# Transformer block with recurrence, several attention forms and adaptive modulation

A Trainium2 kernel in Tile, and a series of changes to it. Each change is traced through the code, then its result is given.

The kernel emits one long program in which weight groups stream through SBUF as high and low F32R halves and accumulate in PSUM tiles tagged `acc`. Side work such as `gemv`, `hgrn_head`, `compress` and `nsa_head` is written as Python generators that `spawn` queues and that are interleaved with the weight groups by an estimated clock. These tasks borrow PSUM through `get`, which creates a fresh tile of tag `s0`, `s1`, `s2` or `d0` with one slot each, and give it back with `rel`. TensorE does matmuls and transposes, ScalarE the table functions, VectorE the elementwise work, and `nc.sync` the loads. The keys in `done` order the emission, and the framework derives slots and semaphores from the accesses to each tile.

## The inputs

The reference program's inputs, by name, type and shape:

~~~text
x: float32 [1, 256, 2048]
w_in: float32 [1, 2048, 11264]
b_gate: float32 [1, 4096]
norm_mix: float32 [1, 2048]
norm_ffn: float32 [1, 2048]
hgrn_lb_logits: float32 [2, 1024]
hgrn_out_gain: float32 [1, 1024]
q_gain: float32 [1, 128]
k_gain: float32 [1, 128]
rel_bias: float32 [1, 8, 191]
w_proj_a: float32 [1, 1024, 2048]
w_proj_b: float32 [1, 1024, 2048]
w_out: float32 [1, 2048, 2048]
w_ffn_in: float32 [1, 2048, 11264]
w_ffn_out: float32 [1, 5632, 2048]
c_2: float32 [1, 2048]
w_ada_2: float32 [1, 2048, 12288]
b_ada_2: float32 [1, 12288]
pre_norm_mix_2: float32 [1, 2048]
post_norm_mix_2: float32 [1, 2048]
w_in_2: float32 [1, 2048, 5656]
cmp_k_pos_2: float32 [1, 32, 128]
cmp_k_w1_2: float32 [1, 4096, 128]
cmp_k_w2_2: float32 [1, 128, 128]
cmp_v_pos_2: float32 [1, 32, 128]
cmp_v_w1_2: float32 [1, 4096, 128]
cmp_v_w2_2: float32 [1, 128, 128]
w_o_2: float32 [1, 2048, 2048]
pre_norm_ffn_2: float32 [1, 2048]
post_norm_ffn_2: float32 [1, 2048]
w_up_2: float32 [1, 2048, 8192]
w_down_2: float32 [1, 8192, 2048]
~~~

## The kernel

This version passes the check below. Parts that the changes do not touch are left out, as marked.

~~~python
from contextlib import ExitStack
import numpy as np
import concourse.bacc as bacc
import concourse.bass as bass
from concourse import mybir
from concourse.bass_utils import run_bass_kernel_spmd
from concourse.tile import TileContext
F32 = mybir.dt.float32
F32R = mybir.dt.float32r
U8 = mybir.dt.uint8
AF = mybir.ActivationFunctionType
OP = mybir.AluOpType
AX = mybir.AxisListType
PSUM = bass.MemoryType.PSUM
T = 256
D = 2048
DFF = 5632
DFF2 = 8192
EPS = 1e-6
NEG = -1.0e30
SCALE = 128 ** -0.5
LN_SET = "natural_log_exp_and_others"
SETS = {AF.Sigmoid: "sigmoid_and_others", AF.Exp: LN_SET, AF.Ln: LN_SET}
COLS = {}
# ... lines 25 to 31 left out
NCOLS = _n
ROWS = {"w_in": D, "w_proj_a": 1024, "w_proj_b": 1024, "w_out": D, "w_ffn_in": D, "w_ffn_out": DFF, "w_ada": D,
        "w_in_2": D, "w_o": D, "w_up": D, "w_down": DFF2}
LAG5, LAG7, LAG8 = 14, 14, 8
LEVELS = (64, 32, 16, 8, 4, 2, 1)
def shape_constants():
# ... lines 38 to 49 left out
    lv = {m: level(m) for m in LEVELS}
    lmat = np.concatenate([lv[64], lv[32], lv[16], lv[8], dn, lv[4], lv[2], lv[1], up], axis=1)
    tri = np.zeros((128, 256), np.float32)
    tri[:, 128:] = np.where(t[None, :] <= t[:, None], 0.0, NEG)
# ... lines 54 to 63 left out
    si2 = np.concatenate([-si, si], 1).reshape(2, 128, 128).transpose(1, 0, 2).reshape(128, 256)
    cst = np.concatenate([ident, lmat, tri, cm.reshape(128, 32), co2, si2], axis=1).astype(np.float32)
    masks = []
    for m in LEVELS:
# ... lines 68 to 71 left out
class Group:
    def __init__(self, w, quads, c0, n, lhs, evac, need=None, lag=2, pre=None, name=""):
        self.w, self.quads, self.c0, self.n = w, list(quads), c0, n
        self.lhs, self.evac, self.need, self.lag, self.pre = lhs, evac, need, lag, pre
        self.chunks = [4 * q + j for q in self.quads for j in range(4)]
        self.acc = {}
        self.name = name
class Task:
    def __init__(self, gen, prio, kind):
        self.gen, self.prio, self.kind, self.ready, self.eng = gen, prio, kind, 0.0, None
class Prog:
    NRAW = 6
    NRING = 5
    LA_AT = {-2: 0, -1: 2, 0: 4}
    MARGIN = 0.2
    NEAR = 0.2
    SLACK = {-2: 99.0, -1: 99.0, 0: 4.0, 1: 3.0, 2: 3.5}
    def __init__(self, tc, ins, out, dbg=None, stop=99):
        self.tc, self.nc, self.ins, self.out, self.dbg, self.stop = tc, tc.nc, ins, out, dbg or {}, stop
        self.clk = {"pe": 0.0, "at": 0.0, "dv": 0.0, "sp": 0.0, "dma": 0.0}
        self.now = 0.0
        self.wr, self.rd, self.turn, self.place, self.bank = {}, {}, {}, {}, {}
        self.cur = 0.0
        self.set = None
        self.tasks = []
        self.queue = []
        self.done = set()
        self.hooks = []
        self.limits = {}
        self.items = []
        self.pairs = []
        self.p = [0, 0]
    @staticmethod
    def width(ap):
        n = 1
        for s in ap.shape[1:]:
            n *= s
        return n
    def slot(self, t, pool, tag, bufs):
        k = (id(pool), tag)
        self.turn[k] = n = self.turn.get(k, -1) + 1
        self.place[t.tensor.name if hasattr(t, "tensor") else t.name] = (k, n % bufs)
    def spans(self, ap):
        name = ap.tensor.name
        lo = hi = ap.offset
        for st, n in list(ap.ap)[1:]:
# ... lines 118 to 131 left out
    def busy(self, k, n):
        return max([0.0] + [d[(k, n), i][0] for d in (self.rd, self.wr) for i in range(8) if ((k, n), i) in d])
    def op(self, eng, dur, outs, ins):
        t = max(self.clk[eng], self.ready_at(ins, eng))
        ks = [k for ap in outs for k in self.spans(ap)]
        for ap in ins:
            if self.in_psum(ap):
                p = self.place[ap.tensor.name]
                w = self.bank.get(p)
                if w and w[1] != eng:
                    t = max(t, w[0] + self.LAT)
        for k in ks:
            for d in (self.wr, self.rd):
                w = d.get(k)
                if w and w[1] != eng:
                    t = max(t, w[0] + self.LAT)
        end = t + dur
        self.clk[eng] = end
        for ap in ins:
            if self.in_psum(ap):
                self.bank[self.place[ap.tensor.name]] = (end + self.TAIL[eng], eng)
            for k in self.spans(ap):
                r = self.rd.get(k)
                if not r or r[0] < end:
                    self.rd[k] = (end, eng)
        done = end + self.TAIL[eng]
        for k in ks:
            self.wr[k] = (done, eng)
        self.cur = max(self.cur, done + self.LAT)
        if self.log is not None:
            self.log[eng].append((t, end, outs[0].tensor.name, ins))
    LAT = 0.06
    TAIL = {"pe": 0.1, "at": 0.1, "dv": 0.05, "dma": 1.5}
    log = None
    @property
    def pe(self):
        return max(self.clk["pe"], self.now)
    @property
    def at(self):
        return self.clk["at"]
    @property
    def dv(self):
        return self.clk["dv"]
    def act(self, out, in_, func=AF.Copy, tset=None, **kw):
        want = tset or SETS.get(func)
        if want and want != self.set:
            self.nc.scalar.preload_act_table_set(want)
            self.set = want
            self.clk["at"] += 1.3
        extra = [v for v in kw.values() if not isinstance(v, (int, float))]
        acc = [kw["accum_out"]] if "accum_out" in kw else []
        fixed = (0.051 if self.in_psum(in_) else 0.094) + 0.093 * len(extra)
        self.op("at", self.width(in_) / 1200.0 + fixed, [out] + acc, [in_] + extra)
        self.nc.scalar.activation(out=out, in_=in_, func=func, **kw)
    @staticmethod
    def in_psum(ap):
        return ap.tensor.name[0] in "asd" and ap.tensor.name.split("_")[0] in ("acc", "s0", "s1", "s2", "d0")
    def vec(self, out, ins, rate=960.0, scalars=()):
        ext = [a for a in scalars if a is not None and not isinstance(a, (int, float))]
        self.op("dv", self.width(out) / rate + 0.068 + 0.062 * len(ext), [out], list(ins) + ext)
    def tt(self, out, a, b, op):
        self.vec(out, (a, b))
        self.nc.vector.tensor_tensor(out=out, in0=a, in1=b, op=op)
    def stt(self, out, a, s, b, op0, op1):
        self.vec(out, (a, b), scalars=(s,))
        self.nc.vector.scalar_tensor_tensor(out=out, in0=a, scalar=s, in1=b, op0=op0, op1=op1)
    def ts(self, out, a, s1, op0, s2=None, op1=None):
        self.vec(out, (a,), 960.0 if self.in_psum(a) else 1920.0, (s1, s2))
        kw = {"op1": op1} if op1 is not None else {}
        self.nc.vector.tensor_scalar(out=out, in0=a, scalar1=s1, scalar2=s2, op0=op0, **kw)
    def ttmax(self, out, a, b, acc):
        self.op("dv", self.width(out) / 960.0 + 0.07, [out, acc], [a, b])
        self.nc.vector.tensor_tensor_reduce(
            out=out, in0=a, in1=b, scale=1.0, scalar=-3.0e38, op0=OP.add, op1=OP.max, accum_out=acc)
    def ttsum(self, out, a, b, acc):
        self.op("dv", self.width(out) / 960.0 + 0.07, [out, acc], [a, b])
        self.nc.vector.tensor_tensor_reduce(
            out=out, in0=a, in1=b, scale=1.0, scalar=0.0, op0=OP.mult, op1=OP.add, accum_out=acc)
    def recip(self, out, a):
        self.vec(out, (a,), 160.0)
        self.nc.vector.reciprocal(out=out, in_=a)
    def vcopy(self, out, a):
        self.vec(out, (a,))
        self.nc.vector.tensor_copy(out=out, in_=a)
    def fill(self, out, v):
        self.vec(out, ())
        self.nc.vector.memset(out, v)
    def cpred(self, out, mask, data):
        self.vec(out, (mask, data))
        self.nc.vector.copy_predicated(out, mask, data)
    def mm(self, out, lhsT, rhs, start=True, stop=True):
        n = self.width(out)
        if lhsT.dtype == F32R:
            c = max(n + 6, 257 if n > 128 else 511)
        else:
            c = max(4 * n + 12, 1022 if n < 96 and self.width(lhsT) > 64 else 500)
        self.op("pe", c / 2400.0, [out], [lhsT, rhs])
        self.nc.tensor.matmul(out, lhsT, rhs, start=start, stop=stop)
    def tr(self, out, in_):
        p = in_.shape[0]
        self.op("pe", 0.11, [out], [in_, self.ident])
        self.nc.tensor.transpose(out, in_, self.ident[:p, :p])
    def dma(self, out, in_):
        n = self.width(out) * out.shape[0] * 4
        ks = self.spans(out)
        t = max(self.clk["sp"], self.now, self.ready_at([in_], "sp"))
        for k in ks:
            for d in (self.wr, self.rd):
                t = max(t, d.get(k, (0.0,))[0] + self.LAT)
        self.clk["sp"] = t + 0.475
        t = max(self.clk["dma"], t + 1.1)
        self.clk["dma"] = end = t + n / 360e3
        for k in ks:
            self.wr[k] = (end + 1.5, "dma")
        self.cur = max(self.cur, end + 1.5)
        if self.log is not None:
            self.log["dma"].append((t, end, out.tensor.name, [in_]))
        self.nc.sync.dma_start(out=out, in_=in_)
    def spawn(self, gen, prio=1, kind=None):
        t = Task(gen, prio, kind)
        t.ready = self.cur
        self.queue.append(t)
# ... lines 254 to 275 left out
    def due(self, t):
        if t.eng:
            return max(t.ready, self.clk[t.eng] - self.NEAR)
        return max(t.ready, max(self.at, self.dv) - self.SLACK[t.prio])
    def hook(self, cond, act):
        self.hooks.append((cond, act))
    def poll(self):
        for h in list(self.hooks):
            if h[0]():
                self.hooks.remove(h)
                h[1]()
# ... lines 287 to 306 left out
    def get(self, kind="s"):
        while True:
            if not self.free[kind]:
                yield "wait"
                continue
            i = min(self.free[kind], key=lambda i: self.busy((id(self.psum), f"{kind}{i}"), 0))
            late = self.busy((id(self.psum), f"{kind}{i}"), 0) - self.pe
            if late <= 0.05:
                break
            yield late
        self.free[kind].remove(i)
        shape = [128, 512] if kind == "s" else [128, 2, 512]
        self.uid += 1
        t = self.psum.tile(shape, F32, tag=f"{kind}{i}", name=f"{kind}{i}_{self.uid}", bufs=1)
        self.slot(t, self.psum, f"{kind}{i}", 1)
        return t, (kind, i)
    def rel(self, k):
        self.free[k[0]].append(k[1])
    def raw_get(self):
        i = self.raw_free.pop(0)
        self.uid += 1
        return self.tile(self.rawp, [128, 1024], f"raw{i}"), i
# ... lines 329 to 345 left out
    def halves(pi, *tiles):
        return [tiles] if pi else [[t[:, j:j + 1] for t in tiles] for j in range(2)]
    def block(self, w, k0, c0, n):
        a = self.ins[w]
        return type(a)(a.tensor, a.offset + ROWS[w] * c0 + k0 * n, [[2 * n, 128], [n, 2], [1, n]])
    def split_ahead(self):
        while self.next_pair < len(self.pairs):
# ... lines 353 to 370 left out
            else:
                h = self.tile(pool, [128, 2, 512], f"wh{j}", dtype=F32R)[:, :, :g.n]
                l = self.tile(pool, [128, 2, 512], f"wl{j}", dtype=F32R)[:, :, :g.n]
# ... lines 374 to 380 left out
    def lend_h(self, end):
        self.ring_free = [("h", 0), ("h", 1)] + [s for s in self.ring_free if s[0] != "h"]
        self.h_until = self.items[end - 1][3] + 1
    def add_ring(self, pool, n):
        for j in range(n):
            self.ring_free.append((pool, j))
        self.retired.discard(id(pool))
    def retire_ring(self, pool, n, then):
        self.retired.add(id(pool))
        self.hook(lambda: sum(1 for s in self.ring_free if s[0] is pool) == n, lambda: (
            [self.ring_free.remove(s) for s in list(self.ring_free) if s[0] is pool], then()))
    def emit(self, tb):
        g, i, kc, pi, w = self.items[self.p[tb]]
        if i == 0:
            self.uid += 1
            g.acc[tb] = self.tile(self.psum, [128, 512], "acc", 3)
# ... lines 397 to 469 left out
    def rstd_of(self, r, ss, n):
        for _ in self.rstd_steps(r, ss, n):
            pass
# ... lines 473 to 490 left out
    def tile(self, pool, shape, tag, bufs=1, dtype=F32):
        self.uid += 1
        t = pool.tile(list(shape), dtype, tag=tag, name=f"{tag}_{self.uid}", bufs=bufs)
        self.slot(t, pool, tag, bufs)
        return t
    def pool(self, name, side):
        self.uid += 1
        g = self.tc.tile_pool(name=f"{name}{self.uid}", bufs=1, side=side, reuse_waits="tile")
        p = g.__enter__()
        return p, (lambda: g.__exit__(None, None, None))
    def col(self, name, j=0, n=1):
        o, w = COLS[name]
        return self.cols[:, o + j:o + j + n]
    def dump(self, name, ap, sl=None):
        if name in self.dbg:
            d = self.dbg[name]
            self.dma(d if sl is None else sl(d), ap)
    def build(self):
# ... lines 509 to 517 left out
        base = es.enter_context(tc.tile_pool(name="base", bufs=1, side="left"))
        self.base = base
        self.rawp = es.enter_context(tc.tile_pool(name="rawp", bufs=1, side="left"))
        ringp = es.enter_context(tc.tile_pool(name="ringp", bufs=1, side="left"))
        self.psum = es.enter_context(tc.tile_pool(name="psum", bufs=1, space=PSUM))
        self.raw_free = list(range(self.NRAW))
        self.ring_free = [(ringp, j) for j in range(self.NRING)]
        self.free = {"s": [0, 1, 2], "d": [0]}
        self.limits = {"hg": 2, "at": 2, "ns": 2, "mo": 2, "gemv": 1}
        self.ident = base.tile([128, 128], F32, name="ident")
        self.cols = base.tile([128, NCOLS], F32, name="colsv")
        self.modc = base.tile([128, 96], F32, name="modc")
        self.stat = base.tile([128, 64], F32, name="stat")
        self.cs = base.tile([128, 16], F32, name="csilu")
        self.gemv_pace = 4.5
        self.phase1()
        es.close()
    def phase1(self):
        nc, ins = self.nc, self.ins
        pad, close_pad = self.pool("pad", "right")
        self.tile(pad, [128, 24], "pad")
        self.es.callback(close_pad)
        xp, close_x = self.pool("xt", "right")
        yp, close_y = self.pool("yt", "right")
        atp, close_at = self.pool("attn", "right")
        hgp, close_hg = self.pool("hgrn", "right")
        xh = self.tile(xp, [128, 16, T], "xh", dtype=F32R)
        xl = self.tile(xp, [128, 16, T], "xl", dtype=F32R)
        yh = self.tile(yp, [128, 16, T], "yh", dtype=F32R)
        yl = self.tile(yp, [128, 16, T], "yl", dtype=F32R)
        self.x1 = dict(xh=xh, xl=xl, yh=yh, yl=yl)
        lmat = self.tile(hgp, [128, 9 * 128], "lmat", dtype=F32R)
        masks = self.tile(hgp, [128, 8 * 128], "masks", dtype=U8)
        gqk = self.stat[:, 0:1]
        rstd = self.stat[:, 2:4]
        self.rstd1 = rstd
        xs = {}
# ... lines 555 to 560 left out
        def xsplit(k):
            v, s = xs[k // 4]
            g = self.col("norm_mix", k)
            self.act(xh[:, k], v[:, k % 4], AF.Copy, scale=g)
            self.stt(xl[:, k], v[:, k % 4], g, xh[:, k].bitcast(F32), OP.mult, OP.subtract)
            self.done.add(("x", k))
# ... lines 567 to 641 left out
        def lhs(tb, k):
            return xh[:, k, tb * 128:(tb + 1) * 128], xl[:, k, tb * 128:(tb + 1) * 128]
        def need0(tb, k):
            return ("x", k)
        groups = []
        def G(c0, evac, **kw):
            groups.append(Group(w, q16, c0, 512, lhs, evac, **kw))
        for s in range(2):
# ... lines 650 to 667 left out
        P = {}
        def open2():
# ... lines 670 to 675 left out
            P["mh"] = self.tile(P["m"], [128, 16, T], "mh", dtype=F32R)
            P["ml"] = self.tile(P["m"], [128, 16, T], "ml", dtype=F32R)
# ... lines 678 to 681 left out
        def bg_row(half, j):
            row = self.tile(P["e"], [128, 512], "bg", 1)
            gate["row"] = row
            bg = ins["b_gate"]
            self.dma(row, type(bg)(bg.tensor, bg.offset + half * D + 512 * j, [[0, 128], [1, 512]]))
        def ev_gate(half, j):
            def ev(tb, ps):
                t = self.tile(P["e"], [128, 512], f"g{half}{tb}")
# ... lines 690 to 695 left out
        def ev_pa(j):
            def ev(tb, ps):
                t = gate[0, tb]
                self.tt(t, ps, t, OP.mult)
            return ev
        def ev_pb(j):
            def ev(tb, ps):
                m, t = gate[0, tb], gate[1, tb]
                self.tt(t, ps, t, OP.mult)
                self.tt(m, m, t, OP.add)
                self.spawn(self.to_split(m, P["mh"], P["ml"], 4 * j, tb, ("m", j, tb)), 0)
            return ev
        def lhs_y(o):
            def f(tb, k):
                sl = slice(tb * 128, (tb + 1) * 128)
                return yh[:, o + k, sl], yl[:, o + k, sl]
            return f
# ... lines 713 to 719 left out
        def lhs_m(tb, k):
            sl = slice(tb * 128, (tb + 1) * 128)
            return P["mh"][:, k, sl], P["ml"][:, k, sl]
        def open3():
# ... lines 724 to 727 left out
            self.xr = self.tile(P["x"], [128, 2, D], "xr")
            self.hh = self.tile(P["h"], [128, 2, 16, 128], "hh", dtype=F32R)
            self.hl = self.tile(P["h"], [128, 2, 16, 128], "hl", dtype=F32R)
# ... lines 731 to 735 left out
        def post3(tb, j):
# ... lines 737 to 740 left out
            jk = self.tile(P["e"], [128, 512], "bg", 1)
# ... lines 742 to 772 left out
        NEXT = 2
        def open4():
# ... lines 775 to 777 left out
            P["fh"] = self.tile(P["f"], [128, 24, T], "fh", dtype=F32R)
            P["fl"] = self.tile(P["f"], [128, 24, T], "fl", dtype=F32R)
# ... lines 780 to 783 left out
        def lhs_h(tb, k):
            return self.hh[:, tb, k], self.hl[:, tb, k]
        def ev_fg(j):
            def ev(tb, ps):
# ... lines 788 to 790 left out
                sg = self.tile(P["f"], [128, 512], "fs", 2)
                self.act(sg, ps, AF.Sigmoid, scale=r)
                g = self.tile(P["f"], [128, 512], f"fg{tb}")
# ... lines 794 to 796 left out
        def ev_fu(j, part, jl):
            def ev(tb, ps):
                hd = self.tile(P["f"], [128, 512], "fs", 2)
                self.stt(hd, ps, rs[:, tb:tb + 1], gate["f", tb], OP.mult, OP.mult)
                self.spawn(self.to_split(hd, P["fh"], P["fl"], 4 * jl, tb, ("hid", j, tb)), 0)
            return ev
        def ev5(j, last):
            def ev(tb, ps):
                sl = self.xr[:, tb, 512 * j:512 * (j + 1)]
                self.tt(sl, ps, sl, OP.add)
                if last:
                    self.spawn(self.square(sl, ss[:, 4 * tb + j:4 * tb + j + 1], P["f"], "fs", ("sq", tb, j)), tb - 2 if j == 3 else 0)
                    if j == 3:
                        if "bufs" not in P:
                            P["bufs"] = [self.tile(P["f"], [128, 512], f) for f in ("fg0", "fg1", "ft0", "ft1")]
# ... lines 812 to 819 left out
            def lhs_f(tb, k, o=4 * j0):
                sl = slice(tb * 128, (tb + 1) * 128)
                return P["fh"][:, k - o, sl], P["fl"][:, k - o, sl]
# ... lines 823 to 839 left out
    def phase6(self, end5, NEXT):
# ... lines 841 to 844 left out
        def lhs_h(tb, k):
            return self.hh[:, tb, k], self.hl[:, tb, k]
        def open6():
# ... lines 848 to 852 left out
            self.oh = self.tile(P["o"], [128, 16, T], "oh", dtype=F32R)
            self.ol = self.tile(P["o"], [128, 16, T], "ol", dtype=F32R)
            r, n = P["r"], P["n"]
            self.rc = self.tile(r, [128, 4, 128], "rc")
            self.tri = self.tile(r, [128, 256], "tri")
            self.cm = self.tile(n, [128, 2, 16], "cm")
# ... lines 859 to 862 left out
            self.kT = self.tile(n, [128, 2, 528], "kT")
            self.vs = self.tile(n, [128, 2, 2, 256], "vs")
            self.vc = self.tile(n, [16, 256], "vc")
            self.qT = self.tile(n, [128, 8, T], "qT")
            self.ng = self.tile(n, [128, 2, 24], "ng")
            self.cpos = self.tile(n, [128, 2, 32], "cpos")
            self.cw2 = self.tile(n, [128, 2, 128], "cw2")
# ... lines 870 to 875 left out
        def wait(*keys):
            while not all(k in self.done for k in keys):
                self.stall()
        def rope(tb, ps, nh):
            t = self.tile(P["r"], [128, 512], "rt", 2)
            u = self.tile(P["r"], [128, 512], "ru", 1)
# ... lines 882 to 892 left out
            return t
        def heads_t(t, nh, dst, key, use_act=True):
            ps, k = yield from self.get()
            for j in range(nh):
# ... lines 897 to 910 left out
        def ev_vg(tb, ps):
            self.act(self.vs[:, 1, tb], ps[:, 0:256])
            self.act(self.ng[:, tb], ps[:, 256:280], AF.Sigmoid)
            self.done.add(("ng", tb))
# ... lines 915 to 931 left out
        def ev_m(s, what):
            def ev(tb, ps):
# ... lines 934 to 936 left out
                if (s, what) not in self.ms:
                    shape = [128, 2, 512] if what == "v" else [128, 4, T]
                    self.ms[s, what] = self.tile(P["mo"], shape, "m" + what)
# ... lines 940 to 949 left out
        def start_retire():
            self.retire_ring(P["ext"], NEXT, close_ext)
        def close_ext():
            P["close_ext"]()
            P["c"], P["close_c"] = self.pool("cmp", "right")
            self.cx = self.tile(P["c"], [128, 4, T], "cx")
            self.done.add("cmpp")
        def open_m():
            P["close_c"]()
            P["mo"], P["close_mo"] = self.pool("moba", "right")
            self.done.add("mop")
        self.hook(lambda: "cmp" in self.done, open_m)
        def need(tb, k):
            return ("h2", k // 4, tb)
# ... lines 964 to 983 left out
        def open7():
            P["close_n"]()
            P["g"], P["close_g"] = self.pool("g7", "left")
            self.og = self.tile(P["g"], [128, 2, D], "og")
            self.gg = self.tile(P["g"], [128, D], "gg")
            self.spawn(self.gate_rows(2, self.gg, "gg2"), 0)
        def ns_done():
            return all(("nsd", h) in self.done for h in range(8))
        def open_ext():
            P["close_mo"]()
            P["ext"], P["close_ext"] = self.pool("ext", "right")
            self.add_ring(P["ext"], NEXT)
        self.hook(ns_done, open7)
        self.hook(lambda: "mop" in self.done and all(("mod_", h) in self.done for h in range(8)), open_ext)
        def lhs_o(tb, k):
            sl = slice(tb * 128, (tb + 1) * 128)
            return self.oh[:, k, sl], self.ol[:, k, sl]
        s2 = self.stat[:, 0:8]
        def sums7(tb, j, ps):
            jk = self.tile(P["g"], [128, 512], "gt", 2)
            self.act(jk, ps, AF.Square, accum_out=ss[:, 4 * tb + j:4 * tb + j + 1])
            js = slice(512 * j, 512 * (j + 1))
            self.tt(self.og[:, tb, js], ps, self.gg[:, js], OP.mult)
# ... lines 1007 to 1033 left out
        def need_o(tb, k):
            return ("nsd", k) if k < 8 else ("mod_", k - 8)
# ... lines 1036 to 1039 left out
        def open8():
# ... lines 1041 to 1044 left out
            P["uh"] = self.tile(P["u"], [128, 16, T], "uh", dtype=F32R)
            P["ul"] = self.tile(P["u"], [128, 16, T], "ul", dtype=F32R)
            self.fa = self.tile(P["u"], [128, 2, D], "fa")
            self.gg = self.tile(P["u"], [128, D], "gg")
# ... lines 1049 to 1051 left out
        def ev8(qd, j):
            def ev(tb, ps):
                wait("p8")
                t = self.tile(P["u"], [128, 512], "ut", 3)
# ... lines 1056 to 1070 left out
        def post9(tb, j):
            js = slice(512 * j, 512 * (j + 1))
            f = self.fa[:, tb, js]
            jk = self.tile(P["u"], [128, 512], "ut", 3)
# ... lines 1075 to 1082 left out
            for i in range(4):
                sl = slice(512 * i, 512 * (i + 1))
                x = self.xr[:, tb, sl]
                self.stt(x, self.fa[:, tb, sl], r, x, OP.mult, OP.add)
# ... lines 1087 to 1089 left out
        for qd in range(4):
# ... lines 1091 to 1093 left out
            def lhs_u(tb, k, o=16 * qd):
                sl = slice(tb * 128, (tb + 1) * 128)
                return P["uh"][:, k - o, sl], P["ul"][:, k - o, sl]
            for j in range(4):
# ... lines 1098 to 1103 left out
        for n in ("close_u", "close_ext", "close_h", "close_x"):
            P[n]()
    def gate_rows(self, piece, dst, key):
        for j in range(4):
            ps, k = yield from self.get()
            for c in range(4):
                o = 16 * piece + 4 * j + c
                self.tr(ps[:, c * 128:(c + 1) * 128], self.modc[:, o:o + 1].to_broadcast([128, 128]))
            yield
            self.act(dst[:, 512 * j:512 * (j + 1)], ps)
            self.rel(k)
        self.done.add(key)
    def compress(self):
        P = self.P
        while not (("cx", 0) in self.done and ("cx", 1) in self.done):
            yield "wait"
        for kv in range(2):
            blk = self.tile(P["c"], [128, 32, 30], "blk", 1)
            pos = self.cpos[:, kv, :, None].to_broadcast([128, 32, 15])
            for g in range(2):
                x = self.cx[:, 2 * kv + g]
                win = type(x)(x.tensor, x.offset, [list(x.ap[0]), [1, 32], [16, 15]])
                self.tt(blk[:, :, 15 * g:15 * g + 15], win, pos, OP.add)
            ps, k = yield from self.get()
            for part in range(4):
                while not self.raw_free:
                    yield "wait"
                t, s = self.raw_get()
                v = t.rearrange("p (l n) -> p l n", l=8)
                self.dma(v, self.ins["cw1"][kv, part].rearrange("d (l n) -> d l n", l=8))
                yield
                for l in range(8):
                    self.mm(ps[:30, :128], blk[:, 8 * part + l, :], v[:, l], part + l == 0, part * 8 + l == 31)
                    if l % 4 == 3:
                        yield
                self.raw_free.append(s)
            sb = self.tile(P["c"], [128, 128], "csb", 2)
            sT = self.tile(P["c"], [128, 32], "csT", 2)
            self.act(sb[:30], ps[:30, :128], AF.Sigmoid)
            self.tt(sb[:30], ps[:30, :128], sb[:30], OP.mult)
            self.rel(k)
            yield
            ps, k = yield from self.get()
            self.tr(ps[:, :30], sb[:30])
            yield
            self.vcopy(sT[:, :30], ps[:, :30])
            self.rel(k)
            yield
            ps, k = yield from self.get()
            if kv == 0:
                self.mm(ps[:, :30], self.cw2[:, 0], sT[:, :30])
                yield
                for g in range(2):
                    self.vcopy(self.kT[:, g, 0:15], ps[:, 15 * g:15 * g + 15])
            else:
                for g in range(2):
                    self.mm(ps[:15, 128 * g:128 * g + 128], sT[:, 15 * g:15 * g + 15], self.cw2[:, 1])
                yield
                self.vcopy(self.vc[0:15, :], ps[:15, 0:256])
            self.rel(k)
        self.raw_keep = 0
        self.done.add("cmp")
    def nsa_head(self, h):
        P = self.P
# ... lines 1168 to 1174 left out
        S = self.tile(n, [128, 800], "nS", 2)
        sm = self.tile(n, [128, 18], "nsm", 2)
        ps, k = yield from self.get()
        self.mm(ps[:, :272], q[:, 0:128], kT[:, 0:272])
        d, kd = yield from self.get("d")
        self.mm(d[:, 0, 0:272], q[:, 128:256], kT[:, 0:272])
        self.mm(d[:, 1, 16:272], q[:, 128:256], kT[:, 272:528])
        yield
        tri2 = self.tri.rearrange("p (b n) -> p b n", b=2)
# ... lines 1184 to 1217 left out
        PT = self.tile(n, [128, 2, 384], "nPT", 2)
        PcT = self.tile(n, [16, 2, 128], "nPc", 2)
# ... lines 1220 to 1241 left out
    def sum4(self, s):
        self.vec(s[:, 0:1], (s,))
        self.nc.vector.tensor_reduce(out=s[:, 0:1], in_=s, axis=AX.X, op=OP.add)
    def square(self, sl, acc, pool, tag, key):
        yield
        jk = self.tile(pool, [128, 512], tag, 2)
        self.act(jk, sl, AF.Square, accum_out=acc)
        self.done.add(key)
    def to_split(self, src, hi, lo, c0, tb, key):
# ... lines 1251 to 1258 left out
        self.done.add(key)
    def norm_mod(self, tb, ss, piece, bufs, key, keys=[]):
        if tb:
            yield
# ... lines 1263 to 1266 left out
        for j in range(4):
            self.spawn(self.norm_mod_part(tb, j, r, piece, bufs, key), tb - 2)
    def norm_mod_part(self, tb, j, r, piece, bufs, key):
        while not bufs:
            yield "wait"
# ... lines 1272 to 1276 left out
        for c in range(4):
            self.tr(ps[:, c * 128:(c + 1) * 128], t[:, c * 128:(c + 1) * 128])
        yield "dv" if j % 2 else "at"
        shift = self.modc[:, 16 * piece + 4 * j:16 * piece + 4 * j + 4]
        scale = self.modc[:, 16 * piece + 16 + 4 * j:16 * piece + 20 + 4 * j]
        if j % 2 == 0:
            for c in range(4):
                self.act(t[:, c * 128:(c + 1) * 128], ps[:, c * 128:(c + 1) * 128], AF.Identity,
                         scale=scale[:, c:c + 1], bias=shift[:, c:c + 1])
        else:
            t3, p3 = (a.rearrange("p (c t) -> p c t", c=4) for a in (t, ps))
            self.tt(t3, p3, scale[:, :, None].to_broadcast([128, 4, 128]), OP.mult)
            yield "dv"
            self.tt(t3, t3, shift[:, :, None].to_broadcast([128, 4, 128]), OP.add)
        self.rel(k)
        yield "at"
        t4 = t.rearrange("p (c t) -> p c t", c=4)
        hi, lo = self.hh[:, tb, 4 * j:4 * j + 4], self.hl[:, tb, 4 * j:4 * j + 4]
        self.act(hi, t4)
        yield "dv"
        self.tt(lo, t4, hi.bitcast(F32), OP.subtract)
        bufs.append(t)
        self.done.add((key, j, tb))
    def gload(self, n, pool):
        if n < len(self.gq) and n not in self.gt:
            c0, j = self.gq[n]
            t = self.tile(pool, [128, 2, 512], "graw", 2)
            self.dma(t, self.block("w_ada", 256 * j, c0, 512))
            self.gt[n] = self.wr[self.spans(t)[0]][0]
            self.gtile[n] = t
        return True
    def gemv(self, pool):
        nc = self.nc
        acc = self.tile(pool, [128, 512], "gacc")
        start = self.pe
        n = 0
        self.gq = [(2048 * piece + 512 * blk, j) for piece in (0, 1, 3, 4, 2, 5) for blk in range(4) for j in range(8)]
        self.gt, self.gtile = {}, {}
        for piece in (0, 1, 3, 4, 2, 5):
            for blk in range(4):
                for j in range(8):
                    if n >= len(self.gq):
                        raise RuntimeError
                    while self.pe < start + n * self.gemv_pace or not self.gload(n, pool):
                        yield "wait"
                    self.gload(n + 1, pool)
                    while self.pe < self.gt[n]:
                        yield "wait"
                    t = self.gtile.pop(n)
                    n += 1
                    for i in range(2):
                        c = self.cs[:, 2 * j + i:2 * j + i + 1]
                        if i + j == 0:
                            self.ts(acc, t[:, i], c, OP.mult)
                        else:
                            self.stt(acc, t[:, i], c, acc, OP.mult, OP.add)
                    if j < 7:
                        yield 0.0
                yield
                ps, k = yield from self.get()
                for c in range(4):
                    self.tr(ps[:, c * 128:(c + 1) * 128], acc[:, c * 128:(c + 1) * 128])
                yield
                o = 16 * piece + 4 * blk
                self.vec(self.modc[:, o:o + 4], (ps,), 960.0 / 128)
                nc.vector.tensor_reduce(
                    out=self.modc[:, o:o + 4], in_=ps.rearrange("p (c t) -> p c t", c=4), axis=AX.X, op=OP.add)
                self.rel(k)
            m = self.modc[:, 16 * piece:16 * piece + 16]
            self.tt(m, m, self.col("b_ada", 16 * piece, 16), OP.add)
            gain = self.col({0: "pre_mix", 2: "post_mix", 3: "pre_ffn", 5: "post_ffn"}[piece // 3 * 3 + (0 if piece % 3 == 1 else 2)], 0, 16)
            if piece % 3 == 1:
                self.stt(m, m, 1.0, gain, OP.add, OP.mult)
            elif piece % 3 == 2:
                self.tt(m, m, gain, OP.mult)
            self.done.add(("mod", piece))
        self.done.add("gemv")
    def wait_for(self, key):
        def f():
            while key not in self.done:
                self.stall()
        return f
    def finish_tasks(self):
        while self.tasks or self.queue or self.hooks:
            n = len(self.tasks) + len(self.queue) + len(self.hooks)
            self.stall()
    def lb_rows(self, hgp, s):
        ps, k = yield from self.get()
        for j in range(4):
            self.tr(ps[:, j * 128:(j + 1) * 128], self.lb[:, 4 * s + j:4 * s + j + 1].to_broadcast([128, 128]))
        yield
        lbr = self.tile(hgp, [128, 512], "lbr")
        oml = self.tile(hgp, [128, 512], "oml")
        self.act(lbr, ps)
        self.ts(oml, ps, -1.0, OP.mult, 1.0, OP.add)
        self.rel(k)
        self.lbrows = (lbr, oml)
        self.done.add(("lbr", s))
    def hset(self, hgp, s):
        if s not in self.hgs:
            self.hgs[s] = dict(
                kq=self.tile(hgp, [128, 4, 2, T], "kq"), lh=self.tile(hgp, [128, 2, 512], "lh", dtype=F32R),
                ll=self.tile(hgp, [128, 2, 512], "ll", dtype=F32R), g=self.tile(hgp, [128, 2, 512], "g"),
                v=self.tile(hgp, [128, 2, 512], "v"))
        return self.hgs[s]
# ... lines 1382 to 1389 left out
    def ev_f(self, hgp, s):
        def ev(tb, ps):
# ... lines 1392 to 1395 left out
            S = self.hset(hgp, s)
            lbr, oml = self.lbrows
            sg = self.tile(hgp, [128, 512], "evt", 1)
            kk = self.tile(hgp, [128, 512], "evu", 2)
# ... lines 1400 to 1408 left out
    def spawn_now(self, gen):
        self.spawn(gen, 0)
        self.pump()
    def ev_q(self, hgp, s):
        def ev(tb, ps):
            S = self.hset(hgp, s)
            sg = self.tile(hgp, [128, 512], "evt", 1)
            kk = self.tile(hgp, [128, 512], "evu", 2)
# ... lines 1417 to 1421 left out
    def ev_g(self, hgp, s, lmat, masks):
        def ev(tb, ps):
            S = self.hset(hgp, s)
            sg = self.tile(hgp, [128, 512], "evt", 1)
            r = self.rstd1[:, tb:tb + 1]
            self.act(sg, ps, AF.Sigmoid, scale=r)
            self.stt(S["g"][:, tb], ps, r, sg, OP.mult, OP.mult)
            if tb == 1:
# ... lines 1430 to 1432 left out
    def ev_i(self, hgp, s):
        def ev(tb, ps):
            while s == 1 and not all(("hgd", h) in self.done for h in range(4)):
                self.stall()
            S = self.hset(hgp, s)
# ... lines 1438 to 1450 left out
    def hgrn_head(self, hgp, S, s, j, lmat, masks):
        h = 4 * s + j
        hs = slice(j * 128, (j + 1) * 128)
        while "setup" not in self.done or not all(("v", s, tb) in self.done for tb in range(2)) or not all(("kq", s, w, tb) in self.done for w in range(2) for tb in range(2)):
            yield "wait"
        kq = S["kq"][:, j]
        A = self.tile(hgp, [128, 3, 128], "A", 2)
        self.fill(A, 0.0)
        A2 = type(A)(A.tensor, A.offset, [list(A.ap[0]), [256, 2], [1, 128]])
        ps, k = yield from self.get()
        for tb in range(2):
            sl = slice(tb * 128, (tb + 1) * 128)
            self.mm(ps[:, sl], kq[:, 0, sl], kq[:, 1, sl])
        yield
        self.cpred(A2, masks[:, None, 7 * 128:8 * 128].to_broadcast([128, 2, 128]),
                   ps[:, :256].rearrange("p (b t) -> p b t", b=2))
        self.rel(k)
        for half in range(2):
            ex = self.tile(hgp, [128, 4, T], "ex", 2)
            for tb in range(2):
                ps, k = yield from self.get()
                c0 = 512 * half + (128 if half and tb else 0)
                self.mm(ps, S["lh"][:, tb, hs], lmat[:, c0:c0 + 512], True, False)
                self.mm(ps, S["ll"][:, tb, hs], lmat[:, c0:c0 + 512], False, True)
                yield
                sl = slice(tb * 128, (tb + 1) * 128)
                pv = ps.rearrange("p (l t) -> p l t", l=4)
                if half and tb:
                    self.act(ex[:, 1:4, sl], pv[:, 0:3], AF.Exp)
                    self.act(ex[:, 0, sl], pv[:, 3], AF.Exp)
                else:
                    self.act(ex[:, :, sl], pv, AF.Exp)
                self.rel(k)
            lv = (64, 32, 16, 8) if half == 0 else (128, 4, 2, 1)
            yield
            for i, m in enumerate(lv):
                n = T // (2 * m)
                sel = type(kq)(kq.tensor, kq.offset, [list(kq.ap[0]), [2 * m, n], [T + m, 2], [1, m]])
                e = ex[:, i].rearrange("p (n two m) -> p n two m", two=2, m=m)
                self.tt(e, e, sel, OP.mult)
                if i % 2 == 1:
                    yield
            for i in range(0, 4, 2):
                ps, k = yield from self.get()
                for ii in (i, i + 1):
                    o = (ii - i) * 256
                    if lv[ii] == 128:
                        self.mm(ps[:, o:o + 128], ex[:, ii, 0:128], ex[:, ii, 128:256])
                        continue
                    for tb in range(2):
                        sl = slice(tb * 128, (tb + 1) * 128)
                        self.mm(ps[:, o + tb * 128:o + (tb + 1) * 128], ex[:, ii, sl], ex[:, ii, sl])
                yield
                for ii in (i, i + 1):
                    o = (ii - i) * 256
                    if lv[ii] == 128:
                        self.act(A[:, 1], ps[:, o:o + 128])
                        continue
                    mi = LEVELS.index(lv[ii])
                    self.cpred(A2, masks[:, None, mi * 128:(mi + 1) * 128].to_broadcast([128, 2, 128]),
                               ps[:, o:o + 256].rearrange("p (b t) -> p b t", b=2))
                self.rel(k)
        yield
        v = S["v"]
        ps, k = yield from self.get()
        self.mm(ps[:, 0:128], A[:, 0], v[:, 0, hs])
        self.mm(ps[:, 128:256], A[:, 1], v[:, 0, hs], True, False)
        self.mm(ps[:, 128:256], A[:, 2], v[:, 1, hs], False, True)
        yield
        y = self.tile(hgp, [128, 2, 128], "y", 2)
        ss = self.tile(hgp, [128, 4], "ss", 2)
# ... lines 1522 to 1525 left out
        for tb in range(2):
            self.stt(y[:, tb], ps[:, tb * 128:(tb + 1) * 128], ss[:, 2 + tb:3 + tb], S["g"][:, tb, hs], OP.mult, OP.mult)
        self.rel(k)
        yield
        ps, k = yield from self.get()
        for tb in range(2):
            self.tr(ps[:, tb * 128:(tb + 1) * 128], y[:, tb])
        yield
        self.split_rows(ps[:, :T], self.x1["yh"][:, h], self.x1["yl"][:, h], self.col("out_gain", h))
        self.rel(k)
        self.done.add(("hgd", h))
    def aset(self, atp, s):
        if s not in self.ats:
            self.ats[s] = dict(
                qT=self.tile(atp, [128, 4, T], "aq"), kT=self.tile(atp, [128, 4, T], "ak"),
                v=self.tile(atp, [128, 2, 512], "av"))
        return self.ats[s]
    def ev_qk(self, atp, s, w):
        def ev(tb, ps):
# ... lines 1545 to 1547 left out
            S = self.aset(atp, s)
            t = self.tile(atp, [128, 512], "aev", 2)
            ss = self.tile(atp, [128, 8], "ass", 2)
# ... lines 1551 to 1553 left out
    def qk_post(self, atp, S, t, ss, tb, s, w):
        junk = self.tile(atp, [128, 384], "aP", 2)[:, :128]
# ... lines 1556 to 1574 left out
    def ev_v(self, atp, s):
        def ev(tb, ps):
            S = self.aset(atp, s)
# ... lines 1578 to 1582 left out
    def attn_head(self, atp, S, s, j):
        h = 4 * s + j
        rb = self.ins["rel"]
        bias = self.tile(atp, [128, 256], "bias", 2)
# ... lines 1587 to 1597 left out
    def softmax_head(self, pool, tag, qT, kT, add0, add1, scale, v, j, oh, ol):
# ... lines 1599 to 1602 left out
        P = self.tile(pool, [128, 384], tag + "P", 2)
        sm = self.tile(pool, [128, 6], tag + "sm", 2)
# ... lines 1605 to 1621 left out
        PT = self.tile(pool, [128, 384], tag + "PT", 2)
# ... lines 1623 to 1632 left out
def block_kernel(tc, ins, out, dbg=None, stop=99):
    with tc.manual_schedule():
        Prog(tc, ins, out, dbg, stop).build()
def chan(v):
    return np.asarray(v, np.float32).reshape(-1, 128).T
def packed(w, cuts):
    return np.concatenate([w[:, a:b].reshape(-1, 2, 128, b - a).transpose(0, 2, 1, 3).ravel() for a, b in zip(cuts, cuts[1:])])
# ... lines 1640 to 1666 left out
def kernel(**inputs):
    arrays = layout(**inputs)
    nc = bacc.Bacc("TRN2", target_bir_lowering=False, num_devices=1)
    ins = {k: nc.dram_tensor(f"in_{k}", v.shape, mybir.dt.from_np(v.dtype), kind="ExternalInput").ap()
           for k, v in arrays.items()}
    out = nc.dram_tensor("out_0_dram", (T, D), F32, kind="ExternalOutput").ap()
# ... lines 1673 to 1677 left out
~~~

## The check

Each version is built for the chip and then run in the instruction-level simulator with its race detector on. The run must end, and the outputs must be finite and agree with the reference within bounds. A version can fail by a data race (a PSUM bank conflict among them), a semaphore race, a deadlock, NaN or inf, wrong values, a read of memory that it has not written, or a refusal by the build. The simulator fills memory that was never written with NaN and refuses most reads of bytes that still belong to an earlier tile. Tile gives a tile its slot at its first write; tiles of one tag take their slots in the order in which the code first writes them, while other ready work may be reordered; a deadlock over slots is found when the kernel is built.

## Change 1, to the kernel above

~~~diff
--- before.py
+++ after.py
@@ -1308,6 +1308,12 @@
     def gemv(self, pool):
         nc = self.nc
         acc = self.tile(pool, [128, 512], "gacc")
+        part = self.tile(pool, [128, 64], "gpart")
+        quad = self.tile(pool, [128, 128], "gquad")
+        self.vec(part[:, 0:32], (self.ident,), 240.0)
+        nc.vector.tensor_reduce(
+            out=part[:, 0:32], in_=self.ident.rearrange("p (q c) -> p c q", c=32), axis=AX.X, op=OP.add)
+        self.vcopy(quad.rearrange("p (q c) -> p q c", c=32), part[:, None, 0:32].to_broadcast([128, 4, 32]))
         start = self.pe
         n = 0
         self.gq = [(2048 * piece + 512 * blk, j) for piece in (0, 1, 3, 4, 2, 5) for blk in range(4) for j in range(8)]
@@ -1332,18 +1338,23 @@
                             self.stt(acc, t[:, i], c, acc, OP.mult, OP.add)
                     if j < 7:
                         yield 0.0
-                yield
-                ps, k = yield from self.get()
-                for c in range(4):
-                    self.tr(ps[:, c * 128:(c + 1) * 128], acc[:, c * 128:(c + 1) * 128])
-                yield
-                o = 16 * piece + 4 * blk
-                self.vec(self.modc[:, o:o + 4], (ps,), 960.0 / 128)
+                yield "dv"
+                flip = t[:, 0]
+                self.vec(flip, (acc,))
+                nc.vector.transpose(flip, acc)
+                self.vec(part[:, 16 * blk:16 * blk + 16], (acc,), 960.0 / 32)
                 nc.vector.tensor_reduce(
-                    out=self.modc[:, o:o + 4], in_=ps.rearrange("p (c t) -> p c t", c=4), axis=AX.X, op=OP.add)
-                self.rel(k)
+                    out=part[:, 16 * blk:16 * blk + 16], in_=flip.rearrange("p (b t) -> p b t", t=32), axis=AX.X, op=OP.add)
+            yield
+            ps, k = yield from self.get()
+            self.mm(ps[:, :64], quad, part)
+            yield
             m = self.modc[:, 16 * piece:16 * piece + 16]
-            self.tt(m, m, self.col("b_ada", 16 * piece, 16), OP.add)
+            bias = self.col("b_ada", 16 * piece, 16)
+            for r in range(4):
+                rows = slice(32 * r, 32 * r + 32)
+                self.tt(m[rows], ps[rows, r:64:4], bias[rows], OP.add)
+            self.rel(k)
             gain = self.col({0: "pre_mix", 2: "post_mix", 3: "pre_ffn", 5: "post_ffn"}[piece // 3 * 3 + (0 if piece % 3 == 1 else 2)], 0, 16)
             if piece % 3 == 1:
                 self.stt(m, m, 1.0, gain, OP.add, OP.mult)
~~~

The change makes `gemv` sum each block with 32x32 vector transposes and reduces into `part`, then combine the quadrants in one matmul against `quad` per piece instead of four PE transposes per block. Two things are to be checked: whether `flip` still owns its `graw` slot until the reduce has read it, and whether `ps[rows, r:64:4]` delivers each channel sum to its own place in `modc`.

`t = self.gtile.pop(n)` comes from tag `graw`, which has two slots. In the pass that consumes load `n`, `self.gload(n + 1, pool)` has already issued the load into the other slot. The slot of `t` is wanted again only by load `n + 2`, requested in the next pass, after `nc.vector.transpose(flip, acc)` and the reduce in the code. The `stt` lines that read `t[:, i]` precede the transpose. `flip` therefore owns its bytes until the reduce has read them.

The 32x32 block transposes and the reduce leave in `part[32q + c, 16 * blk + b]` the sum over `a` of `acc[32q + a, 32b + c]`. Four `blk` passes fill all 64 columns. `quad[k, m]` is 1 where `k % 32 == m % 32`, so `ps[m, x]` is the full 128-partition sum of channel `32x + m % 32`.

Column `i` of `m` holds channel `128i + 32r + c` at partition `32r + c`, which is `x = 4i + r`. The slice `r:64:4` selects those sixteen columns for each of four row groups, and `rel` follows the last read.

Verdict: it passes the check.

Result: the version passed the check.

## Change 2, on top of change 1

This one passes the check and is taken as given; a later change starts from it.

~~~diff
--- before.py
+++ after.py
@@ -85,6 +85,7 @@
     LA_AT = {-2: 0, -1: 2, 0: 4}
     MARGIN = 0.2
     NEAR = 0.2
+    PAD_LEFT, PAD_RIGHT = 32, 56
     SLACK = {-2: 99.0, -1: 99.0, 0: 4.0, 1: 3.0, 2: 3.5}
     def __init__(self, tc, ins, out, dbg=None, stop=99):
         self.tc, self.nc, self.ins, self.out, self.dbg, self.stop = tc, tc.nc, ins, out, dbg or {}, stop
@@ -219,14 +220,22 @@
     def cpred(self, out, mask, data):
         self.vec(out, (mask, data))
         self.nc.vector.copy_predicated(out, mask, data)
-    def mm(self, out, lhsT, rhs, start=True, stop=True):
+    def mm(self, out, lhsT, rhs, start=True, stop=True, **kw):
         n = self.width(out)
         if lhsT.dtype == F32R:
             c = max(n + 6, 257 if n > 128 else 511)
+        elif kw:
+            c = 2 * n + 60
         else:
             c = max(4 * n + 12, 1022 if n < 96 and self.width(lhsT) > 64 else 500)
         self.op("pe", c / 2400.0, [out], [lhsT, rhs])
-        self.nc.tensor.matmul(out, lhsT, rhs, start=start, stop=stop)
+        self.nc.tensor.matmul(out, lhsT, rhs, start=start, stop=stop, **kw)
+    def mm_diag(self, ps, o, a, b, t, w):
+        if w == 128:
+            self.mm(ps[:, o:o + 128], a[:, t:t + 128], b[:, t:t + 128])
+            return
+        for q in range(0, 128, w):
+            self.mm(ps[q:q + w, o + q:o + q + w], a[:, t + q:t + q + w], b[:, t + q:t + q + w], tile_position=(0, q))
     def tr(self, out, in_):
         p = in_.shape[0]
         self.op("pe", 0.11, [out], [in_, self.ident])
@@ -524,18 +533,19 @@
         self.ring_free = [(ringp, j) for j in range(self.NRING)]
         self.free = {"s": [0, 1, 2], "d": [0]}
         self.limits = {"hg": 2, "at": 2, "ns": 2, "mo": 2, "gemv": 1}
-        self.ident = base.tile([128, 128], F32, name="ident")
-        self.cols = base.tile([128, NCOLS], F32, name="colsv")
-        self.modc = base.tile([128, 96], F32, name="modc")
-        self.stat = base.tile([128, 64], F32, name="stat")
-        self.cs = base.tile([128, 16], F32, name="csilu")
+        self.tile(base, [128, self.PAD_LEFT], "padl")
+        self.ident = self.tile(base, [128, 128], "ident")
+        self.cols = self.tile(base, [128, 256], "colsv")[:, :NCOLS]
+        self.modc = self.tile(base, [128, 128], "modc")[:, :96]
+        self.stat = self.tile(base, [128, 64], "stat")
+        self.cs = self.tile(base, [128, 64], "csilu")[:, :16]
         self.gemv_pace = 4.5
         self.phase1()
         es.close()
     def phase1(self):
         nc, ins = self.nc, self.ins
         pad, close_pad = self.pool("pad", "right")
-        self.tile(pad, [128, 24], "pad")
+        self.tile(pad, [128, self.PAD_RIGHT], "pad")
         self.es.callback(close_pad)
         xp, close_x = self.pool("xt", "right")
         yp, close_y = self.pool("yt", "right")
~~~

## Change 3, on top of change 1

~~~diff
--- before.py
+++ after.py
@@ -85,6 +85,7 @@
     LA_AT = {-2: 0, -1: 2, 0: 4}
     MARGIN = 0.2
     NEAR = 0.2
+    PAD_LEFT, PAD_RIGHT = 32, 56
     SLACK = {-2: 99.0, -1: 99.0, 0: 4.0, 1: 3.0, 2: 3.5}
     def __init__(self, tc, ins, out, dbg=None, stop=99):
         self.tc, self.nc, self.ins, self.out, self.dbg, self.stop = tc, tc.nc, ins, out, dbg or {}, stop
@@ -219,14 +220,16 @@
     def cpred(self, out, mask, data):
         self.vec(out, (mask, data))
         self.nc.vector.copy_predicated(out, mask, data)
-    def mm(self, out, lhsT, rhs, start=True, stop=True):
+    def mm(self, out, lhsT, rhs, start=True, stop=True, **kw):
         n = self.width(out)
         if lhsT.dtype == F32R:
             c = max(n + 6, 257 if n > 128 else 511)
+        elif kw:
+            c = n
         else:
             c = max(4 * n + 12, 1022 if n < 96 and self.width(lhsT) > 64 else 500)
         self.op("pe", c / 2400.0, [out], [lhsT, rhs])
-        self.nc.tensor.matmul(out, lhsT, rhs, start=start, stop=stop)
+        self.nc.tensor.matmul(out, lhsT, rhs, start=start, stop=stop, **kw)
     def tr(self, out, in_):
         p = in_.shape[0]
         self.op("pe", 0.11, [out], [in_, self.ident])
@@ -1117,8 +1120,9 @@
         P = self.P
         while not (("cx", 0) in self.done and ("cx", 1) in self.done):
             yield "wait"
+        blk = self.tile(P["c"], [128, 32, 32], "blk")
+        self.fill(blk[:, :, 30:32], 0.0)
         for kv in range(2):
-            blk = self.tile(P["c"], [128, 32, 30], "blk", 1)
             pos = self.cpos[:, kv, :, None].to_broadcast([128, 32, 15])
             for g in range(2):
                 x = self.cx[:, 2 * kv + g]
@@ -1133,21 +1137,25 @@
                 self.dma(v, self.ins["cw1"][kv, part].rearrange("d (l n) -> d l n", l=8))
                 yield
                 for l in range(8):
-                    self.mm(ps[:30, :128], blk[:, 8 * part + l, :], v[:, l], part + l == 0, part * 8 + l == 31)
-                    if l % 4 == 3:
-                        yield
+                    i = l % 4
+                    self.mm(ps[32 * i:32 * i + 32, :128], blk[:, 8 * part + l, :], v[:, l], part + l // 4 == 0,
+                            part == 3 and l > 3, tile_position=(0, 32 * i))
+                yield
                 self.raw_free.append(s)
             sb = self.tile(P["c"], [128, 128], "csb", 2)
-            sT = self.tile(P["c"], [128, 32], "csT", 2)
-            self.act(sb[:30], ps[:30, :128], AF.Sigmoid)
-            self.tt(sb[:30], ps[:30, :128], sb[:30], OP.mult)
+            sT = self.tile(P["c"], [128, 64], "csT", 2)
+            self.act(sb, ps[:, :128])
             self.rel(k)
             yield
             ps, k = yield from self.get()
-            self.tr(ps[:, :30], sb[:30])
+            self.tr(ps[:, :128], sb)
             yield
-            self.vcopy(sT[:, :30], ps[:, :30])
+            self.vec(sT[:, :30], (ps[:, :120],), 240.0)
+            self.nc.vector.tensor_reduce(
+                out=sT[:, :30], in_=ps[:, :128].rearrange("p (i n) -> p n i", i=4)[:, :30], axis=AX.X, op=OP.add)
             self.rel(k)
+            self.act(sT[:, 32:62], sT[:, :30], AF.Sigmoid)
+            self.tt(sT[:, :30], sT[:, :30], sT[:, 32:62], OP.mult)
             yield
             ps, k = yield from self.get()
             if kv == 0:
~~~

The change spreads the `cw1` matmuls of `compress` over four column tiles, with `blk` padded to 32 columns and allocated once, and sums the four partial results after the transpose. Two things are to be checked: whether the four accumulation groups in `ps` each start and accumulate without disturbing one another, and whether the reduce into `sT` adds exactly the four partials of each column before the sigmoid.

Each `l` goes to column tile `i = l % 4`, writing `ps[32 * i:32 * i + 32, :128]` with `tile_position=(0, 32 * i)`, so each tile owns one 32-partition quadrant. `part + l // 4 == 0` holds for `l` 0 to 3 of part 0, one start per quadrant; the other seven matmuls of each group accumulate. The Trainium skill, page "PSUM — Partial Sum Buffer", states that a start clears the written bits of the bank only in the quadrants it writes, and that groups in different quadrants are independent. The four groups leave one another's sums alone.

`blk` is 32 columns wide, with columns 30 and 31 zeroed by `fill` and columns 0 to 29 rewritten for each `kv`, so all 128 rows of `ps` are written before `self.act(sb, ps[:, :128])`. The transpose puts row `32i + n` at column `32i + n`. The view `"p (i n) -> p n i"` with `i=4`, cut to 30, makes the reduce add columns `n`, `n + 32`, `n + 64` and `n + 96`. That is 4 times 8 matmuls, all 32 `l` steps, and the sigmoid product follows on the complete sum.

Verdict: it passes the check.

Result: the version passed the check.

## Change 4, on top of change 2

~~~diff
--- before.py
+++ after.py
@@ -1480,8 +1480,7 @@
         A2 = type(A)(A.tensor, A.offset, [list(A.ap[0]), [256, 2], [1, 128]])
         ps, k = yield from self.get()
         for tb in range(2):
-            sl = slice(tb * 128, (tb + 1) * 128)
-            self.mm(ps[:, sl], kq[:, 0, sl], kq[:, 1, sl])
+            self.mm_diag(ps, tb * 128, kq[:, 0], kq[:, 1], tb * 128, 32)
         yield
         self.cpred(A2, masks[:, None, 7 * 128:8 * 128].to_broadcast([128, 2, 128]),
                    ps[:, :256].rearrange("p (b t) -> p b t", b=2))
@@ -1519,8 +1518,7 @@
                         self.mm(ps[:, o:o + 128], ex[:, ii, 0:128], ex[:, ii, 128:256])
                         continue
                     for tb in range(2):
-                        sl = slice(tb * 128, (tb + 1) * 128)
-                        self.mm(ps[:, o + tb * 128:o + (tb + 1) * 128], ex[:, ii, sl], ex[:, ii, sl])
+                        self.mm_diag(ps, o + tb * 128, ex[:, ii], ex[:, ii], tb * 128, max(32, 2 * lv[ii]))
                 yield
                 for ii in (i, i + 1):
                     o = (ii - i) * 256
~~~

The change replaces the full 128x128 score matmuls in `hgrn_head` with `mm_diag`, which computes only diagonal blocks of 32, 64 or 128 columns. Two things are to be checked: whether every set entry of `masks` falls inside a block that `mm_diag` computes for that level, and whether every byte of `ps` that `cpred` reads has been written since `get` returned that tile.

At level `m`, `sel` pairs the lower half of each `2 * m` block with its upper half, so useful scores lie inside aligned blocks of `2 * m`. The width `max(32, 2 * lv[ii])` is a multiple of that, so each pair is computed. The seven levels cover every unequal pair within 128, leaving the first product its diagonal, which width 32 contains.

`get` returns a new tile of tag `f"{kind}{i}"` with `bufs=1`, in a slot that earlier tiles used. In the first product, `mm_diag` writes four 32x32 blocks for each `tb`: 8 blocks, 8192 words. The first `cpred` then takes `ps[:, :256]` as data, 128 times 256, or 32768 words.

The 24576 words off the blocks were not written through this tile. They still belong to the slot's earlier tile or were never written, and the check refuses either read. The mask does not narrow the access pattern.

Verdict: it reads memory that it has not written, or goes out of bounds.

Result: the version read memory that it had not written, or went out of bounds.

~~~text
RuntimeError: Attempt to read data for psum tensor s2_281_913 (id: 16) accessed memory that's potentially conflicting with
  - s2_189_619 (line 329, 
~~~
